# A change to a kernel

A Trainium2 kernel in Tile. Each change is traced through the code before it is run; then its result is given, and at the end why.

## The inputs

From the reference program:

~~~python
D_MODEL = 4096
BATCH = 1
SEQ = 256
DEPTH = 1
DEC_BATCH = 8
DEC_SEQ = 1
PAST_LEN = 2048
PAGE_SIZE = 128
D_MIX = D_MODEL
A_WIDTH = D_MIX // 4
A_HEADS = 8
A_HEAD_DIM = A_WIDTH // A_HEADS
A_PATTERNS = ((128, 1), (512, 4), (2048, 16))
A_WIN_MAX = 2048
B_WIDTH = D_MIX // 4
B_POOLS = (2, 4, 8, 16)
B_GROUPS = 4
B_GROUP_W = B_WIDTH // B_GROUPS
B_BUF = 15
C_WIDTH = D_MIX // 2
C_HEADS = 16
C_HEAD_DIM = C_WIDTH // C_HEADS
C_CONV = 4
C_CHUNK = 64
IN_SPLITS = (A_WIDTH, A_WIDTH, A_WIDTH, A_WIDTH, B_WIDTH, B_WIDTH,
             C_WIDTH, C_WIDTH, C_WIDTH, C_WIDTH, C_HEADS, C_HEADS)
D_IN = 4 * A_WIDTH + 2 * B_WIDTH + 4 * C_WIDTH + 2 * C_HEADS
RMS_EPS = 1e-6
kernel_name = 'hybrid_dilated_pool_gdn_step'
_drawn_inputs = setup_inputs
def setup_inputs(seed: int = 0) -> dict:
    key = jax.random.key(seed)
    ks = jax.random.split(key, 18)
    f32 = jnp.float32
    a_buf = min(A_WIN_MAX, PAST_LEN)
    def nrm(k, shape, scale=1.0):
        return jax.random.normal(k, shape, f32) * scale
    return {
        'x_prompt': nrm(ks[0], (BATCH, SEQ, D_MODEL)),
        'x_sample': nrm(ks[1], (DEC_BATCH, DEC_SEQ, D_MODEL)),
        'cache_win_k': nrm(ks[2], (DEPTH, DEC_BATCH, a_buf, A_HEADS, A_HEAD_DIM)),
        'cache_win_v': nrm(ks[3], (DEPTH, DEC_BATCH, a_buf, A_HEADS, A_HEAD_DIM)),
        'state_pool': nrm(ks[4], (DEPTH, DEC_BATCH, B_BUF, B_WIDTH)),
        'state_conv': nrm(ks[5], (DEPTH, DEC_BATCH, C_CONV - 1, 3 * C_WIDTH)),
        'state_delta': nrm(ks[6], (DEPTH, DEC_BATCH, C_HEADS, C_HEAD_DIM, C_HEAD_DIM), 0.1),
        'norm_w': 1.0 + nrm(ks[7], (DEPTH, D_MODEL), 0.02),
        'w_in': nrm(ks[8], (DEPTH, D_MODEL, D_IN), D_MODEL ** -0.5),
        'conv_w': nrm(ks[9], (DEPTH, C_CONV, 3 * C_WIDTH), C_CONV ** -0.5),
        'a_log': jnp.log(jax.random.uniform(ks[10], (DEPTH, C_HEADS), f32, 1.0, 16.0)),
        'dt_bias': nrm(ks[11], (DEPTH, C_HEADS), 0.1),
        'delta_norm_w': 1.0 + nrm(ks[12], (DEPTH, C_HEAD_DIM), 0.02),
        'pool_w': nrm(ks[13], (DEPTH, B_GROUPS, B_GROUP_W, B_GROUP_W), B_GROUP_W ** -0.5),
        'pool_scale': 1.0 + nrm(ks[14], (DEPTH, B_WIDTH), 0.02),
        'w_out': nrm(ks[15], (DEPTH, D_MIX, D_MODEL), D_MIX ** -0.5),
        'final_norm_w': 1.0 + nrm(ks[16], (D_MODEL,), 0.02),
    }
def setup_inputs(seed=0):
    import zlib
    import numpy as np
    out = dict(_drawn_inputs(seed))
    spreads = {}
    factors = {}
    for name, (base, spread) in spreads.items():
        noise = np.random.default_rng([zlib.crc32(name.encode()), seed]).standard_normal(out[name].shape)
        drawn = base * np.exp(spread * noise) if base else spread * noise
        out[name] = jnp.asarray(drawn.astype(out[name].dtype))
    for name, factor in factors.items():
        out[name] = (out[name] * factor).astype(out[name].dtype)
    return out
~~~

## The kernel

This version passes the check below. Parts that the changes do not touch are left out, as marked.

~~~python
import numpy as np
import concourse.bass as bass
import concourse.tile as tile
from concourse import mybir
F32 = mybir.dt.float32
F32R = mybir.dt.float32r
AF = mybir.ActivationFunctionType
ALU = mybir.AluOpType
AX = mybir.AxisListType
P = 128
NP = 256
NB = 8
NT = NP + NB
NK = 32
KC = 8
NCH = NK // KC
AH, CH = 8, 16
# ... lines 18 to 20 left out
N_IN = 113
N_OUT = 32
NEG = -1.0e30
def tile_plan():
    plan = [("ab", 0)] + [("k", h) for h in range(CH)]
# ... lines 26 to 34 left out
class Seg:
    def __init__(self, ap, size):
        self.ap, self.free, self.open, self.size = ap, [(0, size)], True, size
    def take(self, o, n):
        i = next(i for i, f in enumerate(self.free) if f[0] == o)
        size = self.free.pop(i)[1]
# ... lines 41 to 50 left out
        self.free = out
    def empty(self):
        return self.free == [(0, self.size)]
# ... lines 54 to 60 left out
        self.eng, self.fixed, self.each, self.pointer, self.used = eng, fixed, each, pointer, 0.0
# ... lines 62 to 72 left out
class Builder:
    def __init__(self, nc, tc, d, pools):
        self.nc, self.tc, self.d = nc, tc, d
        self.pool, self.r1p, self.xp, self.psp, self.drp = pools
        self.gens, self.evacs = [], []
        self.done = set()
# ... lines 79 to 91 stand in the diff
        self.r1 = [self.r1p.tile([P, 2, NT], F32, tag=f"r1_{h}", name=f"xr{h}") for h in range(CH)]
        arena = self.pool.tile([P, ARENA], F32, name="arena")
# ... lines 94 to 99 stand in the diff
        for s in self.segs:
            if s.open:
                for o, size in s.free:
                    if size >= n and (best is None or size < best[0]):
                        best = (size, s, o)
        if best is None:
            return None
        _, s, o = best
        s.take(o, n)
        return Buf(s, o, n)
    def get(self, n):
        while True:
            b = self.try_alloc(n)
            if b is not None:
                return b
            yield
# ... lines 116 to 128 left out
    def now(self, n):
        b = self.try_alloc(n)
        assert b is not None, ("no room", n)
        return b
    def rel(self, *bufs):
        if self.later:
            self.later.append(lambda: self.rel(*bufs))
            return
        for b in bufs:
            assert b.live
            b.live = False
            b.seg.release(b.off, b.n)
    def bank(self):
        while not self.banks:
            yield
        return self.banks.pop(0)
    def relb(self, *bs):
        if self.later:
            self.later.append(lambda: self.relb(*bs))
            return
# ... lines 149 to 154 stand in the diff
            yield
    def mm(self, out, lhsT, rhs, start=True, stop=True):
        self.later.append(lambda: self.t.matmul(out, lhsT=lhsT, rhs=rhs, start=start, stop=stop))
# ... lines 158 to 160 left out
    def flush(self):
        todo, self.later = self.later, []
        for f in todo:
            f()
    def tt(self, out, a, b, op):
        self.v.tensor_tensor(out=out, in0=a, in1=b, op=op)
    def ts(self, out, a, s1, op0, s2=None, op1=None):
        if op1 is None:
            self.v.tensor_scalar(out=out, in0=a, scalar1=s1, scalar2=None, op0=op0)
        else:
            self.v.tensor_scalar(out=out, in0=a, scalar1=s1, scalar2=s2, op0=op0, op1=op1)
    def stt(self, out, a, s, b, op0, op1, accum=None):
        kw = {} if accum is None else {"accum_out": accum}
        self.v.scalar_tensor_tensor(out=out, in0=a, scalar=s, in1=b, op0=op0, op1=op1, **kw)
    def act(self, out, in_, func, **kw):
        self.s.activation(out=out, in_=in_, func=func, **kw)
# ... lines 177 to 187 left out
        self.ones = take(128)
        self.rstd = take(NT)
        self.nw = take(NK)
        self.fnw = take(NK)
# ... lines 192 to 195 left out
        self.half = take(2)
# ... lines 197 to 200 left out
        self.al = take(2)
# ... lines 202 to 213 left out
    def late_const(self):
# ... lines 215 to 219 left out
        self.cst = [self.now(192) for _ in range(2)]
# ... lines 221 to 224 left out
        for i in range(2):
            g.dma_start(out=self.cst[i].ap, in_=d["scT"][:, i * 192:(i + 1) * 192])
        g.dma_start(out=self.cmask.ap, in_=d["cmask"])
        c = [self.cols.ap[:, i * 32:(i + 1) * 32] for i in range(10)]
        self.gc, self.bt, self.eg, self.neg, self.sse, self.bk2, self.rk, self.kdc, self.gL, self.egl = c
# ... lines 230 to 267 stand in the diff
        which, b, part = j // 128, (j // 16) % 8, j % 16
        n = 2047 * 1024 // 16
        src = self.d["ck" if which == 0 else "cv"][b].rearrange("s c -> (s c)")
        dst = self.d["o_wk" if which == 0 else "o_wv"][b].rearrange("s c -> (s c)")
        self.sy.dma_start(
            out=dst[part * n:(part + 1) * n].rearrange("(r c) -> r c", r=16),
            in_=src[1024 + part * n:1024 + (part + 1) * n].rearrange("(r c) -> r c", r=16),
        )
# ... lines 276 to 309 stand in the diff
        self.act(self.XH[:, k, :], x, AF.Copy, scale=w)
        self.stt(self.XL[:, k, :], x, w, self.XH[:, k, :].bitcast(F32), ALU.mult, ALU.subtract)
    def square_x(self, q):
        if q == 0:
            self.ssum = [self.now(NT), self.now(NT)]
        sq = self.now(4 * NT)
        a = sq.ap.rearrange("p (k n) -> p k n", k=4)
        for i in range(2):
            self.act(a[:, 2 * i:2 * i + 2], self.r1[2 * q + i], AF.Square)
        if q == 0:
            self.v.tensor_reduce(out=self.ssum[0].ap, in_=a.rearrange("p k n -> p n k"), axis=AX.X, op=ALU.add)
        else:
            t = self.now(NT)
            self.v.tensor_reduce(out=t.ap, in_=a.rearrange("p k n -> p n k"), axis=AX.X, op=ALU.add)
            self.tt(self.ssum[q % 2].ap, self.ssum[(q - 1) % 2].ap, t.ap, ALU.add)
            self.rel(t)
        self.rel(sq)
    def x_norm(self):
# ... lines 328 to 333 stand in the diff
    def norm_from(self, ps, out):
        self.act(out, ps, AF.Sqrt, scale=1.0 / (NK * P), bias=self.eps)
        self.v.reciprocal(out=out, in_=out)
# ... lines 337 to 350 stand in the diff
        self.stt(z.ap, th.ap, 1.0, z.ap, ALU.add, ALU.mult)
        self.rel(th)
# ... lines 353 to 357 left out
    def ev_conv(self, kind, h, ps):
        ct = {"q": 0, "k": 16, "v": 32}[kind] + h
        oi = h if kind == "k" else 16 + 2 * h + (kind == "v")
        ci, cj = divmod(oi, 8)
        cst, cstage = self.cst[ci % 2].ap, self.cstage[ci % 2].ap
        e, cb, tb = yield from self.get_all(292, 288, 288)
        z = None
        if kind != "k":
            z = yield from self.get(NT)
# ... lines 367 to 369 left out
        self.g.tensor_copy(out=st[:, :, 0:3],
# ... lines 371 to 383 stand in the diff
        for j in range(1, 4):
            self.stt(c, ext[:, j:j + 288], self.cw[:, ct * 4 + j:ct * 4 + j + 1], c, ALU.mult, ALU.add)
        self.rel(e)
# ... lines 387 to 408 left out
    def ev_ab(self, ps):
        ab = self.now(NT)
# ... lines 411 to 430 stand in the diff
        yield
        one = yield from self.get(128)
        self.v.memset(one.ap, 1.0)
        for t in range(2):
            self.v.tensor_tensor_scan(out=a[0:CH, t * P:(t + 1) * P], data0=one.ap[0:CH],
# ... lines 436 to 439 left out
        self.s_gc = self.drp.tile([CH, NP], F32, name="s_gc")
        self.s_eb = self.drp.tile([2, CH, NB], F32, name="s_eb")
        self.sy.dma_start(out=self.s_gc, in_=a[0:CH, 0:NP])
        self.sy.dma_start(out=self.s_eb[0], in_=a[0:CH, NP:NT])
        self.sy.dma_start(out=self.s_eb[1], in_=a[32:48, NP:NT])
# ... lines 445 to 453 left out
        self.rel(ab)
        self.done.add("gates")
        yield
        self.act(self.eg, self.gc, AF.Exp)
        yield
# ... lines 459 to 465 stand in the diff
            self.stt(D.ap[:, w], gcb.ap[:, w], self.gc[:, 2 * h + t:2 * h + t + 1], self.cmask.ap,
                     ALU.subtract, ALU.min)
        self.act(D.ap, D.ap, AF.Exp)
    def kk(self, h):
# ... lines 470 to 476 stand in the diff
        for t in range(2):
            k = kt[:, t * P:(t + 1) * P]
            self.mm(b[:, t * P:(t + 1) * P], k, k)
        c = slice(2 * h, 2 * h + 2)
        self.g.tensor_copy(out=self.gL[:, c], in_=gcb.ap[:, P - 1::P])
# ... lines 482 to 518 left out
    def invert(self):
# ... lines 520 to 547 left out
        for hb in range(4):
            self.start(self.assemble(hb))
        yield
    def assemble(self, hb):
# ... lines 552 to 555 left out
        c0 = 8 * hb
# ... lines 557 to 571 left out
        self.s.copy(out=xt[96:128], in_=b[96:128, 0:256])
# ... lines 573 to 628 left out
    def sample_worker(self):
        yield from self.wait("stab", *[("E", h) for h in range(CH)])
        bufs = yield from self.get_all(512, 512, 512, 512, 8)
        while self.sample_next < 2 * CH:
            i = self.sample_next
            self.sample_next += 1
            yield from self.sample(i // 2, i % 2, *bufs)
# ... lines 636 to 641 stand in the diff
        E = [kt[:, NT + t * P:NT + (t + 1) * P] for t in range(2)]
# ... lines 643 to 658 left out
        self.mm(b[:, 0:P], E[0], R.ap[:, w[0]])
        for t in range(2):
            self.mm(bq[:, w[t]], kt[:, w[t]], q.ap[:, w[t]])
            self.tr(bq[:, NP + t * P:NP + (t + 1) * P], q.ap[:, w[t]])
# ... lines 663 to 668 stand in the diff
        yield
        self.s.copy(out=S.ap[:, w[0]], in_=b[:, 0:P])
        self.relb(b)
        for t in range(2):
            self.stt(D.ap[:, w[t]], bq[:, w[t]], col(self.bk2, t), D.ap[:, w[t]], ALU.mult, ALU.mult)
# ... lines 674 to 686 left out
        self.s.copy(out=Y.ap[:, w[1]], in_=b[:, 0:P])
# ... lines 688 to 694 left out
        self.sy.dma_start(out=self.d["o_dp"][h], in_=S.ap[:, w[1]])
# ... lines 696 to 725 left out
    def put_mix(self, mt, base, m, c0, c1):
        hi, lo = mt[:, base + c0:base + c1], mt[:, base + NT + c0:base + NT + c1]
        self.s.copy(out=hi, in_=m.ap[:, c0:c1])
        yield
        self.tt(lo, m.ap[:, c0:c1], hi.bitcast(F32), ALU.subtract)
        yield
    def sample_tab(self):
# ... lines 733 to 740 stand in the diff
                         in_=self.kall.rearrange("d (h b) -> d h b", b=NB // 2))
        yield
        b = yield from self.bank()
        self.mm(b[:, 0:1], sqb.ap, self.ones[:, 0:1])
# ... lines 745 to 759 left out
        self.s.copy(out=self.stab.ap, in_=b[:, 0:384])
        self.relb(b)
        self.rel(cb)
        self.done.add("stab")
        yield
# ... lines 765 to 777 stand in the diff
        junk = [jk.ap[:, i * P:(i + 1) * P] for i in range(4)]
        c0 = h * NB + f * n
        hs = slice(c0, c0 + n)
        eg, a1, a2 = (self.stab.ap[:, i * P + c0:i * P + c0 + n] for i in range(3))
# ... lines 782 to 795 left out
        self.sy.dma_start(out=self.d["o_ds"][h, :, f * 512:(f + 1) * 512], in_=Sb.ap)
# ... lines 797 to 802 left out
    def sample_end(self):
# ... lines 804 to 819 left out
        yield from self.wait(*[("g", h) for h in range(CH)])
# ... lines 821 to 854 left out
        self.s.copy(out=vt.ap, in_=b2[:, 0:NP])
# ... lines 856 to 870 left out
        self.s.copy(out=pt.ap, in_=b[:, 0:384])
# ... lines 872 to 890 left out
        self.s.copy(out=t[:, 0:NT], in_=m.ap)
# ... lines 892 to 894 left out
    def attn_s(self, h, rep):
# ... lines 896 to 899 left out
        loads = [("kg", i) for i in range(4)] + [("vg", i) for i in range(4)]
        here = []
        def ahead(n):
            while loads and len(here) < n:
                t = free.pop() if free else self.try_alloc(5 * P)
# ... lines 905 to 919 stand in the diff
        self.rel(rep)
# ... lines 921 to 942 stand in the diff
        self.v.tensor_reduce(out=s.ap[:, 21:22], in_=sc, axis=AX.X, op=ALU.max)
# ... lines 944 to 952 left out
        self.mm(b[:, 0:1], mrow[0:1, 0:128], self.ones[0:1, 0:1])
        yield
        self.act(s.ap[:, 22:23], b[:, 0:1], AF.Copy, scale=-SCALE)
        self.relb(b)
# ... lines 957 to 974 stand in the diff
        self.tt(junk[2], junk[2], junk[3], ALU.add)
        self.tt(junk[0], junk[0], junk[1], ALU.add)
        self.tt(junk[0], junk[0], junk[2], ALU.add)
        b = yield from self.bank()
        self.mm(b[:, 0:NB], junk[0], self.ssel)
# ... lines 980 to 986 left out
        self.tt(g.ap[:, NP:NT], s.ap[:, 32:40], g.ap[:, NP:NT], ALU.mult)
        self.rel(jk, s)
        self.nas_run -= 1
        self.have(CH + h, g)
        yield
# ... lines 992 to 998 stand in the diff
        g = t // 2
        w = 2 << g
# ... lines 1001 to 1007 stand in the diff
            nb = (n0, n1)[lv % 2]
            self.tt(nb.ap[:, sh:], cur[:, sh:], cur[:, :NP - sh], ALU.add)
            self.s.copy(out=nb.ap[:, 0:sh], in_=cur[:, 0:sh])
            cur = nb.ap
# ... lines 1012 to 1019 left out
        self.stt(p.ap[:, NP:NT], s8, 1.0 / w, u.ap[:, NP:NT], ALU.mult, ALU.subtract)
        self.rel(n0, n1, f, sp, u)
        self.pu[t] = p
        self.done.add(("pu", t))
        yield
# ... lines 1025 to 1031 stand in the diff
            b = yield from self.bank()
            for ct in range(2):
                self.mm(b[:, 0:NT], pw.ap[:, ct * 256 + dt * P:ct * 256 + (dt + 1) * P], self.pu[2 * g + ct].ap,
# ... lines 1035 to 1038 left out
        for dt in range(2):
# ... lines 1040 to 1043 left out
            self.relb(bs[dt])
            self.have(CH + AH + t, m)
            yield
    def ev_y(self, m, ps):
# ... lines 1048 to 1090 stand in the diff
            v0, s0 = self.v.used, self.s.used
            try:
                next(g)
            except StopIteration:
                (self.evacs if g in self.evacs else self.gens).remove(g)
            cost = (self.v.used - v0, self.s.used - s0)
            self.guess[key] = tuple(max(x, y) for x, y in zip(cost, self.guess.get(key, (0.0, 0.0))))
            for i in range(2):
                self.credit[i] -= cost[i]
            if g in self.gens and max(cost) > .05:
# ... lines 1101 to 1107 stand in the diff
        kind, i = self.plan[m]
        if kind == "ab":
            self.start(self.ev_ab(ps), True)
        elif kind in ("q", "k", "v"):
# ... lines 1112 to 1117 left out
        elif kind in ("g", "ga", "gb"):
# ... lines 1119 to 1139 left out
                if i % 2:
                    self.start(self.pool_g(i // 2))
# ... lines 1142 to 1180 stand in the diff
                    self.start(self.a_tab())
                    self.sy.dma_start(out=self.d["o_po"], in_=self.d["sp"][:, 1:, :])
                    self.sy.dma_start(out=self.d["o_co"], in_=self.d["sc"][:, 1:, :])
                self.step()
            if m >= N_IN:
                if m == N_IN and c == 0:
                    self.mix2 = self.xp.tile([P, CH, 2 * NT], F32R, tag="xl", name="mix2")
# ... lines 1188 to 1194 left out
                guard = 0
                while not all(k in self.mix for k in range(c * KC, (c + 1) * KC)) or (c < 2 and "C" not in self.done):
                    for k in sorted(self.mixf):
                        self.split_mix(k)
                        del self.mixf[k]
                    self.step(True)
                    self.flush()
                    self.forced += 1
                    guard += 1
                    assert guard < 400, (sorted(self.mix), self.done)
                if m == N_IN and c == 3:
                    guard = 0
                    while self.evacs or self.gens:
                        self.step(True)
                        self.flush()
# ... lines 1210 to 1227 stand in the diff
        while self.evacs or self.gens or self.later:
            self.step(True)
            self.flush()
# ... lines 1231 to 1239 stand in the diff
CAP = (1.5, 1.6)
def build_kernel(nc, tc, d):
    with tc.manual_schedule():
        with tc.tile_pool(name="pool", bufs=1) as pool, tc.tile_pool(name="r1p", bufs=1) as r1p, \
                tc.tile_pool(name="xp", bufs=1) as xp, \
                tc.tile_pool(name="psp", bufs=1, space=bass.MemoryType.PSUM) as psp, \
                tc.tile_pool(name="drp", bufs=1, space=bass.MemoryType.DRAM) as drp:
# ... lines 1247 to 1252 left out
def _constants():
# ... lines 1254 to 1267 left out
    sc = np.zeros((NB, 16, 21), np.float32)
# ... lines 1269 to 1281 left out
    return np.concatenate([np.arange(16, 32), np.stack([np.arange(16), np.arange(32, 48)], axis=1).ravel()])
def _rows():
    return np.concatenate([np.arange(1920, 2048), np.arange(1536, 1920, 4), np.arange(0, 1536, 16)])
def _layouts(inp):
    f = {k: np.asarray(v) for k, v in inp.items()}
    a = _constants()
# ... lines 1288 to 1303 stand in the diff
    a["nw"] = f["norm_w"][0].reshape(NK, P).T
    a["fnw"] = f["final_norm_w"].reshape(NK, P).T
    a["cw"] = f["conv_w"][0].reshape(4, 48, P).transpose(2, 1, 0).reshape(P, 192)
    a["al"] = np.stack([f["a_log"][0], f["dt_bias"][0]], axis=1)
# ... lines 1308 to 1311 left out
    for n, src in (("kg", "cache_win_k"), ("vg", "cache_win_v")):
# ... lines 1313 to 1352 left out
~~~

## The check

Each version is built for the chip and then run in the instruction-level simulator with its race detector on. The run must end, and the outputs must be finite and agree with the reference within bounds. A version can fail by a data race, a semaphore race, a deadlock, NaN or inf, wrong values, a read of memory that it has not written, or a refusal by the build. The simulator fills memory that was never written with NaN and refuses most reads of bytes that still belong to an earlier tile. Tile gives a tile its slot at its first write; tiles of one tag take their slots in the order in which the code first writes them, while other ready work may be reordered; a deadlock over slots is found when the kernel is built. The race detector takes semaphore waits and drains, with what follows from them, as order. Queue order serves between TensorE's matmuls and transposes, except in the row-tile case below; on another engine it does not order a compute instruction's write after an earlier compute instruction's read, whatever the distance. It also counts as data races, when nothing orders them, two engines on one PSUM bank and 32-partition quadrant, reads included; two matmuls from different row tiles of one tiling mode into one bank and quadrant; and two Pool instructions in which different Q7 cores both read or both write the same 16 partitions, the cores being counted from each operand's start partition. A wait on an engine's compute instruction covers its earlier compute instructions. Most reads of SBUF or PSUM bytes last written under another tensor's name are refused, padding included.

## Change 1, to the kernel above

~~~diff
--- before.py
+++ after.py
@@ -79,13 +79,15 @@
         self.v = Meter(nc.vector, .07, .00104, .06)
         self.s = Meter(nc.scalar, .2, .00083, .09)
         self.g, self.t, self.sy = nc.gpsimd, nc.tensor, nc.sync
+        self.ld = (nc.sync, nc.scalar, nc.gpsimd)[LDQ]
         self.guess = {}
         self.later = []
         self.credit = [0.0, 0.0]
+        self.tick = 0
     def setup_space(self):
         n = self.n = {}
-        self.H = [self.pool.tile([P, KC * 128], F32R, name=f"wh{i}") for i in range(3)]
-        self.L = [self.pool.tile([P, KC * 128], F32R, name=f"wl{i}") for i in range(3)]
+        self.H = [self.pool.tile([P, KC * 128], F32R, name=f"wh{i}") for i in range(HB)]
+        self.L = [self.pool.tile([P, KC * 128], F32R, name=f"wl{i}") for i in range(HB)]
         self.raw = [self.pool.tile([P, 2 * KC * 128], F32, name=f"raw{i}") for i in range(3)]
         self.XH = self.xp.tile([P, NK, NT], F32R, tag="xh", name="xh")
         self.XL = self.xp.tile([P, NK, NT], F32R, tag="xl", name="xl")
@@ -94,6 +96,8 @@
         self.segs = [Seg(arena, ARENA)]
         self.main_ps = [self.psp.tile([P, 512], F32, name=f"mps{i}") for i in range(3)]
         self.banks = [self.psp.tile([P, 512], F32, name=f"sps{i}") for i in range(5)]
+        self.first_ps = self.main_ps + self.banks[:4]
+        self.banks = self.banks[4:]
         self.mix = {}
     def try_alloc(self, n):
         best = None
@@ -149,6 +153,9 @@
         self.banks.extend(bs)
     def wait(self, *flags):
         while not all(f in self.done for f in flags):
+            yield
+    def due(self, slot):
+        while self.tick < slot + DMA_WAIT:
             yield
     def pause(self, n):
         for _ in range(n):
@@ -230,38 +237,56 @@
     def setup_stream(self):
         self.chunks = []
         self.loads = []
-        groups = [[0, 1, 2]] + [[m] for m in range(3, N_IN)]
-        groups += [[N_IN, N_IN + 1, N_IN + 2]] + [[m] for m in range(N_IN + 3, N_IN + N_OUT)]
-        for gr in groups:
-            if len(gr) > 1:
-                for c in range(NCH):
-                    for m in gr:
-                        self.loads.append((m, c * KC, KC, len(self.chunks)))
-                        self.chunks.append((m, c, len(self.loads) - 1, 0))
+        def add(m, k0, nk, chunk):
+            i = len(self.loads)
+            for j in range(0, nk, chunk):
+                self.chunks.append((m, k0 + j, chunk, i, j))
+            if m < FIRST:
+                place, frees = (i // 2 % 3, i % 2), i - 6
             else:
-                m = gr[0]
-                for half in range(NCH // 2):
-                    self.loads.append((m, 2 * half * KC, 2 * KC, len(self.chunks) + 1))
-                    for j in range(2):
-                        self.chunks.append((m, 2 * half + j, len(self.loads) - 1, j))
+                full = i - self.n_first
+                place, frees = (full % 3, 0), (i - 3 if full >= 3 else self.n_first - 5 + 2 * full)
+            self.loads.append((m, k0, nk, len(self.chunks) - 1, place, frees))
+        for k0, nk in ((0, 4), (4, 4), (8, 8), (16, 8), (24, 8)):
+            for m in range(FIRST):
+                add(m, k0, nk, nk)
+        self.n_first = len(self.loads)
+        self.first_chunks = len(self.chunks)
+        for m in range(FIRST, N_IN):
+            for k0 in range(0, NK, 2 * KC):
+                add(m, k0, 2 * KC, KC)
+        for k0 in range(0, NK, KC):
+            for m in range(N_IN, N_IN + 3):
+                add(m, k0, KC, KC)
+        for m in range(N_IN + 3, N_IN + N_OUT):
+            for k0 in range(0, NK, 2 * KC):
+                add(m, k0, 2 * KC, KC)
         self.next_load = 0
+        self.freed_load = -1
         self.next_copy = 0
         self.n_copy = 256
         self.owed = 0.0
-    def emit_load(self):
-        i = self.next_load
-        if i >= len(self.loads):
-            return
-        self.next_load += 1
-        m, k0, nk, _ = self.loads[i]
-        src = self.d["win"][m] if m < N_IN else self.d["wout"][m - N_IN]
-        self.sy.dma_start(out=self.raw[i % 3][:, :nk * 128], in_=src[:, k0 * 128:(k0 + nk) * 128])
-        if i >= 12:
-            phase = next(x for x, last in enumerate(PHASES) if m < last)
-            self.owed += SHARE[phase] * nk / (2 * KC)
-            while self.owed >= 1.0 and self.next_copy < self.n_copy:
-                self.owed -= 1.0
-                self.emit_copy()
+    def load_place(self, i):
+        slot, half = self.loads[i][4]
+        return self.raw[slot][:, half * KC * 128:]
+    def emit_loads(self, limit=None):
+        while self.next_load < len(self.loads) and self.loads[self.next_load][5] <= self.freed_load:
+            if limit is not None and self.next_load >= limit:
+                return
+            i = self.next_load
+            self.next_load += 1
+            m, k0, nk = self.loads[i][:3]
+            if m == 0:
+                src, w = self.d["wab"], 64
+            else:
+                src, w = (self.d["win"][m - 1] if m < N_IN else self.d["wout"][m - N_IN]), 128
+            self.sy.dma_start(out=self.load_place(i)[:, :nk * w], in_=src[:, k0 * w:(k0 + nk) * w])
+            if i >= self.n_first:
+                phase = next(x for x, last in enumerate(PHASES) if m < last)
+                self.owed += SHARE[phase] * nk / (2 * KC)
+                while self.owed >= 1.0 and self.next_copy < self.n_copy:
+                    self.owed -= 1.0
+                    self.emit_copy()
     def emit_copy(self):
         j = self.next_copy
         self.next_copy += 1
@@ -276,34 +301,52 @@
     def emit_split(self, n):
         if n >= len(self.chunks):
             return
-        m, c, li, j = self.chunks[n]
-        raw = self.raw[li % 3][:, j * KC * 128:(j + 1) * KC * 128]
-        h, l = self.H[n % 3], self.L[n % 3]
+        m, _, nk, li, j = self.chunks[n]
+        h, l = self.H[n % HB], self.L[n % HB]
+        if m == 0:
+            raw = self.load_place(li)[:, j * 64:(j + nk) * 64].rearrange("p (k c) -> p k c", c=64)
+            hl = h[:, :nk * 128].rearrange("p (k c) -> p k c", c=128)
+            h, l = hl[:, :, 0:64], hl[:, :, 64:128]
+        else:
+            raw = self.load_place(li)[:, j * 128:(j + nk) * 128]
+            h, l = h[:, :nk * 128], l[:, :nk * 128]
         self.s.copy(out=h, in_=raw)
         self.v.tensor_tensor(out=l, in0=raw, in1=h.bitcast(F32), op=ALU.subtract)
         if self.loads[li][3] == n:
-            self.emit_load()
+            self.freed_load = li
+            self.emit_loads()
     def rhs(self, m, k):
         if m < N_IN:
             return self.XH[:, k, :], self.XL[:, k, :]
         t = self.mix[k]
         return t[:, 0:NT], t[:, NT:2 * NT]
+    def main_bank(self, m):
+        if m < 7:
+            return self.first_ps[m], None
+        return self.main_ps[m % 3], (m - 7 + 1 if m < 9 else 0 if m == 9 else m - 3)
     def emit_main(self, n):
-        m, c, _, _ = self.chunks[n]
-        ps = self.main_ps[m % 3][:, :NT]
-        h, l = self.H[n % 3], self.L[n % 3]
-        for i in range(KC):
-            k = c * KC + i
+        m, k0, nk, _, _ = self.chunks[n]
+        ps = self.main_bank(m)[0][:, :NT]
+        h, l = self.H[n % HB], self.L[n % HB]
+        for i in range(nk):
+            k = k0 + i
             if i == PE_AT:
                 self.flush()
             xh, xl = self.rhs(m, k)
             w = slice(i * 128, (i + 1) * 128)
+            if m == 0:
+                last = k == NK - 1
+                if last:
+                    self.t.matmul(ps[0:64], lhsT=h[:, i * 128:i * 128 + 64], rhs=xl, start=False, stop=False)
+                self.t.matmul(ps, lhsT=h[:, w], rhs=xh, start=(k == 0), stop=last)
+                if not last:
+                    self.t.matmul(ps[0:64], lhsT=h[:, i * 128:i * 128 + 64], rhs=xl, start=False, stop=False)
+                continue
             self.t.matmul(ps, lhsT=h[:, w], rhs=xh, start=(k == 0), stop=False)
             self.t.matmul(ps, lhsT=h[:, w], rhs=xl, start=False, stop=False)
             self.t.matmul(ps, lhsT=l[:, w], rhs=xh, start=False, stop=(k == NK - 1))
-    def load_x(self, r):
-        for h in range(4 * r, 4 * r + 4):
-            self.sy.dma_start(out=self.r1[h], in_=self.d["xT"][:, 2 * h:2 * h + 2, :])
+    def load_x(self, h):
+        self.sy.dma_start(out=self.r1[h], in_=self.d["xT"][:, 2 * h:2 * h + 2, :])
     def split_x(self, k):
         x = self.r1[k // 2][:, k % 2, :]
         w = self.nw[:, k:k + 1]
@@ -328,6 +371,7 @@
         b = self.banks.pop(0)
         self.mm(b[:, :NT], self.ones, self.ssum[1].ap)
         self.flush()
+        self.credit = [-3.0, -2.0]
         self.norm_from(b[:, :NT], self.rstd)
         self.relb(b)
         self.rel(*self.ssum)
@@ -337,14 +381,14 @@
     def ev_plain(self, kind, i, ps):
         z = yield from self.get(NT)
         self.tt(z.ap, ps, self.rstd, ALU.mult)
-        self.emptied += 1
+        self.empt.add(self.owner[id(ps)])
         self.z[kind, i] = z
         self.done.add((kind, i))
         yield
     def ev_gate(self, kind, i, ps):
         z, th = yield from self.get_all(NT, NT)
         self.stt(z.ap, ps, 0.5, self.rstd, ALU.mult, ALU.mult)
-        self.emptied += 1
+        self.empt.add(self.owner[id(ps)])
         yield
         self.act(th.ap, z.ap, AF.Tanh)
         yield
@@ -371,13 +415,13 @@
                            in_=cst[:, cj * 24:(cj + 1) * 24].rearrange("p (b j) -> p b j", j=3))
         self.tt(ext[:, 3:259], ps[:, 0:NP], self.rstd[:, 0:NP], ALU.mult)
         self.tt(st[:, :, 3], ps[:, NP:NT], self.rstd[:, NP:NT], ALU.mult)
-        self.emptied += 1
+        self.empt.add(self.owner[id(ps)])
         self.g.tensor_copy(out=cstage[:, cj * 11:cj * 11 + 3], in_=ext[:, 256:259])
         self.g.tensor_copy(out=cstage[:, cj * 11 + 3:cj * 11 + 11], in_=st[:, :, 3])
         if cj == 7:
             self.sy.dma_start(out=self.d["o_cv"][:, ci * 88:(ci + 1) * 88], in_=cstage)
             if ci + 2 < 6:
-                self.sy.dma_start(out=cst, in_=self.d["scT"][:, (ci + 2) * 192:(ci + 3) * 192])
+                self.ld.dma_start(out=cst, in_=self.d["scT"][:, (ci + 2) * 192:(ci + 3) * 192])
         yield
         c = cb.ap
         self.act(c, ext[:, 0:288], AF.Copy, scale=self.cw[:, ct * 4:ct * 4 + 1])
@@ -411,20 +455,24 @@
         wk = self.now(3 * NT)
         a = ab.ap
         x, w, e = (wk.ap[0:CH, i * NT:(i + 1) * NT] for i in range(3))
-        self.g.memset(a, 0.0)
         al = self.al
-        self.act(al[0:CH, 0:1], al[0:CH, 0:1], AF.Exp)
-        self.ts(al[0:CH, 0:1], al[0:CH, 0:1], -1.0, ALU.mult)
-        self.tt(x, ps[0:CH], self.rstd[0:CH], ALU.mult)
-        self.tt(a[32:48], ps[32:48], self.rstd[32:48], ALU.mult)
-        self.emptied += 1
-        yield
+        self.s.copy(out=a[0:64], in_=ps[64:128])
+        self.tt(a[0:64], a[0:64], ps[0:64], ALU.add)
+        self.tt(x, a[0:CH], self.rstd[0:CH], ALU.mult)
+        self.tt(a[32:48], a[32:48], self.rstd[32:48], ALU.mult)
+        self.empt.add(self.owner[id(ps)])
         self.ts(x, x, al[0:CH, 1:2], ALU.add)
         self.stt(w, x, -1.0, x, ALU.mult, ALU.max)
+        yield
+        self.act(al[0:CH, 0:1], al[0:CH, 0:1], AF.Exp)
         self.act(a[32:48], a[32:48], AF.Tanh, scale=0.5)
         self.act(e, w, AF.Exp, scale=-1.0)
+        self.s.used += 1.3
+        yield
         self.act(e, e, AF.Ln, bias=1.0)
-        yield
+        self.s.used += 2.6
+        yield
+        self.ts(al[0:CH, 0:1], al[0:CH, 0:1], -1.0, ALU.mult)
         self.ts(a[32:48], a[32:48], 0.5, ALU.mult, 0.5, ALU.add)
         self.stt(x, x, 0.0, e, ALU.max, ALU.add)
         self.ts(x, x, al[0:CH, 0:1], ALU.mult)
@@ -459,7 +507,7 @@
         self.ts(self.neg, self.eg, -1.0, ALU.mult)
         yield
     def load_decay(self, h, gcb):
-        self.sy.dma_start(out=gcb.ap, in_=self.s_gc[h:h + 1, :].to_broadcast([P, NP]))
+        self.ld.dma_start(out=gcb.ap, in_=self.s_gc[h:h + 1, :].to_broadcast([P, NP]))
     def decay(self, h, gcb, D):
         for t in range(2):
             w = slice(t * P, (t + 1) * P)
@@ -470,7 +518,7 @@
         yield from self.wait("gates")
         gcb, D = yield from self.get_all(NP, NP)
         self.load_decay(h, gcb)
-        yield from self.pause(DMA_WAIT)
+        yield from self.due(self.tick)
         self.decay(h, gcb, D)
         kt = self.kt[h]
         b = yield from self.bank()
@@ -636,6 +684,7 @@
         self.rel(*bufs)
     def delta(self, h, R, kd, D, o, S, X, sq):
         self.load_decay(h, X)
+        asked = self.tick
         yield from self.wait(("q", h), ("v", h), ("E", h))
         kt = self.kt[h]
         q, v = self.z["q", h], self.z["v", h]
@@ -663,6 +712,7 @@
         yield
         self.s.copy(out=Y.ap[:, w[0]], in_=b[:, 0:P])
         self.relb(b)
+        yield from self.due(asked)
         self.decay(h, X, D)
         b = yield from self.bank()
         self.mm(b[:, 0:P], kd.ap[:, w[0]], Y.ap[:, w[0]])
@@ -733,8 +783,8 @@
         sqb, cb = yield from self.get_all(128, 16)
         self.tt(sqb.ap, self.kall, self.kall, ALU.mult)
         c = cb.ap
-        self.sy.dma_start(out=c[:, 0:1], in_=self.s_eb[0].rearrange("h b -> (h b)").unsqueeze(1))
-        self.sy.dma_start(out=c[:, 1:2], in_=self.s_eb[1].rearrange("h b -> (h b)").unsqueeze(1))
+        self.ld.dma_start(out=c[:, 0:1], in_=self.s_eb[0].rearrange("h b -> (h b)").unsqueeze(1))
+        self.ld.dma_start(out=c[:, 1:2], in_=self.s_eb[1].rearrange("h b -> (h b)").unsqueeze(1))
         self.s_k = self.drp.tile([CH, 2, P, NB // 2], F32, name="s_k")
         self.s_q = self.drp.tile([CH, 2, P, NB // 2], F32, name="s_q")
         self.sy.dma_start(out=self.s_k.rearrange("h f d b -> d (h f) b"),
@@ -765,13 +815,13 @@
     def sample(self, h, f, Sb, kb, qb, jk, sm):
         yield from self.wait(("q", h), ("v", h))
         n = NB // 2
-        self.sy.dma_start(out=Sb.ap, in_=self.d["sdT"][h, :, f * 512:(f + 1) * 512])
-        self.sy.dma_start(out=kb.ap, in_=self.s_k[h, f:f + 1].rearrange("f d b -> f (d b)").to_broadcast([P, 512]))
+        self.ld.dma_start(out=Sb.ap, in_=self.d["sdT"][h, :, f * 512:(f + 1) * 512])
+        self.ld.dma_start(out=kb.ap, in_=self.s_k[h, f:f + 1].rearrange("f d b -> f (d b)").to_broadcast([P, 512]))
         if f == 0:
             self.sy.dma_start(out=self.s_q[h].rearrange("f d b -> d f b"),
                              in_=self.qall[:, h * NB:(h + 1) * NB].rearrange("d (f b) -> d f b", f=2))
-        self.sy.dma_start(out=qb.ap, in_=self.s_q[h, f:f + 1].rearrange("f d b -> f (d b)").to_broadcast([P, 512]))
-        yield from self.pause(DMA_WAIT)
+        self.ld.dma_start(out=qb.ap, in_=self.s_q[h, f:f + 1].rearrange("f d b -> f (d b)").to_broadcast([P, 512]))
+        yield from self.due(self.tick)
         S = Sb.ap.rearrange("p (b k) -> p b k", b=n)
         k = kb.ap.rearrange("p (k b) -> p b k", b=n)
         q = qb.ap.rearrange("p (k b) -> p b k", b=n)
@@ -905,15 +955,15 @@
                 if t is None:
                     return
                 name, i = loads.pop(0)
-                self.sy.dma_start(out=t.ap, in_=self.d[name][h, :, i * 5 * P:(i + 1) * 5 * P])
-                here.append(t)
+                self.ld.dma_start(out=t.ap, in_=self.d[name][h, :, i * 5 * P:(i + 1) * 5 * P])
+                here.append((t, self.tick))
         qkv, s, jk, t0 = yield from self.get_all(384, 184, 512, 5 * P)
         free = [t0]
-        ahead(2)
+        ahead(AHEAD)
         b = yield from self.bank()
         for i in range(3):
             self.tr(b[:, i * P:(i + 1) * P], rep.ap[:, i * P:(i + 1) * P])
-        ahead(2)
+        ahead(AHEAD)
         yield
         self.s.copy(out=qkv.ap, in_=b[:, 0:384])
         self.relb(b)
@@ -921,22 +971,22 @@
         for name, i in (("o_wk", 1), ("o_wv", 2)):
             self.sy.dma_start(out=self.d[name][:, 2047, h * P:(h + 1) * P],
                              in_=qkv.ap[0:P:16, i * P:(i + 1) * P])
-        ahead(2)
+        ahead(AHEAD)
         yield
         junk = [jk.ap[:, i * P:(i + 1) * P] for i in range(4)]
         qr, kr, vr = (qkv.ap[:, i * P:(i + 1) * P] for i in range(3))
         sc = s.ap[:, 0:21]
         mrow = s.ap[:, 48:184]
         for c in range(4):
-            while not here:
-                ahead(2)
+            while not here or self.tick < here[0][1] + DMA_WAIT:
+                ahead(AHEAD)
                 yield
             for j in range(5):
                 r = 5 * c + j
-                self.stt(junk[r % 4], here[0].ap[:, j * P:(j + 1) * P], 1.0, qr, ALU.mult, ALU.mult,
+                self.stt(junk[r % 4], here[0][0].ap[:, j * P:(j + 1) * P], 1.0, qr, ALU.mult, ALU.mult,
                          accum=sc[:, r:r + 1])
-            free.append(here.pop(0))
-            ahead(2)
+            free.append(here.pop(0)[0])
+            ahead(AHEAD)
             yield
         self.stt(junk[0], kr, 1.0, qr, ALU.mult, ALU.mult, accum=sc[:, 20:21])
         self.tt(sc, sc, self.sbias, ALU.add)
@@ -957,18 +1007,18 @@
         self.act(sc, sc, AF.Exp, scale=SCALE, bias=s.ap[:, 22:23], accum_out=s.ap[:, 23:24])
         yield
         for c in range(4):
-            while not here:
-                ahead(2)
+            while not here or self.tick < here[0][1] + DMA_WAIT:
+                ahead(AHEAD)
                 yield
             for j in range(5):
                 r = 5 * c + j
-                src, p = here[0].ap[:, j * P:(j + 1) * P], sc[:, r:r + 1]
+                src, p = here[0][0].ap[:, j * P:(j + 1) * P], sc[:, r:r + 1]
                 if r < 4:
                     self.ts(junk[r], src, p, ALU.mult)
                 else:
                     self.stt(junk[r % 4], src, p, junk[r % 4], ALU.mult, ALU.add)
-            free.append(here.pop(0))
-            ahead(2)
+            free.append(here.pop(0)[0])
+            ahead(AHEAD)
             yield
         self.stt(junk[0], vr, sc[:, 20:21], junk[0], ALU.mult, ALU.add)
         self.rel(qkv, *free)
@@ -992,7 +1042,7 @@
     def a_tab(self):
         yield from self.wait(("g", 13))
         self.abias = yield from self.get(384)
-        self.sy.dma_start(out=self.abias.ap, in_=self.d["abias"])
+        self.ld.dma_start(out=self.abias.ap, in_=self.d["abias"])
         yield from self.pause(2)
         self.done.add("atab")
     def pool_u(self, t):
@@ -1001,7 +1051,7 @@
         u = self.z["u", t]
         self.sy.dma_start(out=self.d["o_u"][t], in_=u.ap)
         sp, p, f, n0, n1 = yield from self.get_all(120, NT, 32, NP, NP)
-        self.sy.dma_start(out=sp.ap, in_=self.d["spT"][:, t * 120:(t + 1) * 120])
+        self.ld.dma_start(out=sp.ap, in_=self.d["spT"][:, t * 120:(t + 1) * 120])
         cur = u.ap[:, 0:NP]
         for lv in range(g + 1):
             sh = 1 << lv
@@ -1025,7 +1075,7 @@
     def pool_g(self, g):
         yield from self.wait(("u", 2 * g + 1))
         pw = yield from self.get(512)
-        self.sy.dma_start(out=pw.ap, in_=self.d["pw"][:, g * 512:(g + 1) * 512])
+        self.ld.dma_start(out=pw.ap, in_=self.d["pw"][:, g * 512:(g + 1) * 512])
         yield from self.wait(("pu", 2 * g), ("pu", 2 * g + 1))
         bs = []
         for dt in range(2):
@@ -1048,43 +1098,55 @@
         if m == 0:
             self.y = self.xp.tile([P, NK, NT], F32, tag="xh", name="y")
             self.acc = [self.now(NT), self.now(NT)]
+            self.last = self.now(NT)
         y = self.y[:, m, :]
         self.tt(y, ps, self.xr[m // 4 % 2].ap[:, m % 4 * NT:(m % 4 + 1) * NT], ALU.add)
-        self.emptied += 1
-        yield
-        sq = yield from self.get(NT)
-        self.act(sq.ap if m else self.acc[0].ap, y, AF.Square)
-        yield
-        if m:
+        self.empt.add(self.owner[id(ps)])
+        yield
+        if m == N_OUT - 1:
+            self.act(self.last.ap, y, AF.Square)
+        elif m == 0:
+            self.act(self.acc[0].ap, y, AF.Square)
+        else:
+            sq = yield from self.get(NT)
+            self.act(sq.ap, y, AF.Square)
+        self.act(y, y, AF.Copy, scale=self.fnw[:, m:m + 1])
+        yield
+        if 0 < m < N_OUT - 1:
             self.tt(self.acc[m % 2].ap, self.acc[(m - 1) % 2].ap, sq.ap, ALU.add)
-        self.rel(sq)
+            self.rel(sq)
         if m % 4 == 3 and m + 5 < N_OUT:
             self.load_res(m // 4 + 2)
         yield
     def load_res(self, i):
-        self.sy.dma_start(out=self.xr[i % 2].ap.rearrange("p (k n) -> p k n", k=4),
+        self.ld.dma_start(out=self.xr[i % 2].ap.rearrange("p (k n) -> p k n", k=4),
                           in_=self.d["xT"][:, 4 * i:4 * i + 4, :])
+    def finish_early(self):
+        self.nb = self.banks.pop(0)
+        self.mm(self.nb[:, :NT], self.ones, self.acc[(N_OUT - 2) % 2].ap, True, False)
+        self.act(self.half[:, 1:2], self.half[:, 1:2], AF.Sqrt)
     def finish(self):
-        b = self.banks.pop(0)
-        self.mm(b[:, :NT], self.ones, self.acc[(N_OUT - 1) % 2].ap)
+        self.mm(self.nb[:, :NT], self.ones, self.last.ap, False, True)
         self.flush()
         rs = self.now(NT)
-        self.norm_from(b[:, :NT], rs.ap)
-        for q in range(8):
-            for i in range(4):
-                m = 4 * q + i
-                self.stt(self.y[:, m, :], self.y[:, m, :], self.fnw[:, m:m + 1], rs.ap, ALU.mult, ALU.mult)
-            self.sy.dma_start(out=self.d["o_y"][:, 4 * q:4 * q + 4, :], in_=self.y[:, 4 * q:4 * q + 4, :])
+        self.norm_from(self.nb[:, :NT], rs.ap)
+        m = 0
+        for n in (1, 2, 3, 4, 4, 4, 5, 5, 4):
+            y = self.y[:, m:m + n, :]
+            self.tt(y, y, rs.ap.unsqueeze(1).to_broadcast([P, n, NT]), ALU.mult)
+            self.sy.dma_start(out=self.d["o_y"][:, m:m + n, :], in_=y)
+            m += n
     def start(self, g, front=False):
         (self.evacs if front else self.gens).append(g)
     def step(self, free=False):
+        self.tick += 1
         for i in range(2):
             self.credit[i] = min(self.credit[i] + RATE[i], CAP[i])
         ran = []
         for g in self.evacs + self.gens:
             key = (g.gi_code, g.gi_frame.f_lineno, g.gi_yieldfrom and g.gi_yieldfrom.gi_frame
                    and g.gi_yieldfrom.gi_frame.f_lineno)
-            need = self.guess.get(key, (0.0, 0.0))
+            need = self.guess.get(key, GUESS)
             if not free and any(need[i] > max(self.credit[i], 0.0) and need[i] > .05
                                 and self.credit[i] < CAP[i] - .01 for i in range(2)):
                 continue
@@ -1101,7 +1163,15 @@
                 ran.append(g)
         self.gens = [g for g in self.gens if g not in ran] + ran
     def tile_done(self, m):
-        ps = self.main_ps[m % 3][:, :NT]
+        ps = self.main_bank(m)[0][:, :NT]
+        self.owner[id(ps)] = m
+        self.keep.append(ps)
+        if 3 <= m < 7:
+            def give():
+                while m not in self.empt:
+                    yield
+                self.relb(self.first_ps[m])
+            self.start(give())
         if m >= N_IN:
             self.start(self.ev_y(m - N_IN, ps), True)
             return
@@ -1142,39 +1212,45 @@
     def build(self):
         self.plan = tile_plan()
         self.z, self.kt, self.pu, self.mixf, self.parts = {}, {}, {}, {}, {}
-        self.nkk = self.ndelta = self.nsample = self.ndone = self.delta_next = self.sample_next = self.emptied = self.forced = self.nattn = self.nadone = self.nas_run = self.ndrun = 0
+        self.nkk = self.ndelta = self.nsample = self.ndone = self.delta_next = self.sample_next = self.forced = self.nattn = self.nadone = self.nas_run = self.ndrun = 0
+        self.owner, self.empt, self.keep = {}, set(), []
         self.setup_space()
         self.setup_const()
         self.setup_stream()
+        self.act(self.half[:, 1:2], self.half[:, 1:2], AF.Copy)
         self.load_x(0)
-        for _ in range(3):
-            self.emit_load()
+        self.emit_loads(1)
         self.load_x(1)
-        for k in range(KC):
-            self.split_x(k)
-            if k == 1:
-                self.emit_split(0)
-            if k == 4:
-                self.emit_split(1)
+        self.emit_loads(3)
+        self.load_x(2)
+        self.emit_loads(4)
+        self.load_x(3)
+        self.emit_loads()
+        self.split_x(0)
+        self.split_x(1)
+        self.emit_split(0)
+        self.split_x(2)
+        self.split_x(3)
+        self.emit_split(1)
+        if HB > 3:
+            self.emit_split(2)
+        next_k, next_q, next_x = 4, 0, 4
         for n in range(len(self.chunks)):
             self.slot = n
-            m, c, _, _ = self.chunks[n]
-            if n < 12:
-                r, i = divmod(n, 3)
-                if r < 3:
-                    if i == 2 and r < 2:
-                        self.load_x(r + 2)
-                    for k in range((3, 3, 2)[i]):
-                        self.split_x((r + 1) * KC + 3 * i + k)
-                if n >= 3:
-                    r, i = (n - 3) // 3, (n - 3) % 3
-                    if i < 2:
-                        self.square_x(2 * r + i)
-                if n == 11:
-                    self.square_x(6)
-                    self.square_x(7)
+            m, c = self.chunks[n][0], self.chunks[n][1] // KC
+            if n < self.first_chunks:
+                r, i = divmod(n, FIRST)
+                for _ in range(X_LOADS[r][i]):
+                    self.load_x(next_x)
+                    next_x += 1
+                for _ in range(X_SPLITS[r][i]):
+                    self.split_x(next_k)
+                    next_k += 1
+                for _ in range(X_SQUARES[r][i]):
+                    self.square_x(next_q)
+                    next_q += 1
             else:
-                if n == 12:
+                if n == self.first_chunks:
                     self.x_norm()
                     self.late_const()
                     self.dg = self.now(1024)
@@ -1210,18 +1286,27 @@
                         self.forced += 1
                         guard += 1
                         assert guard < 400
-            if c == 0:
+            before = self.main_bank(m)[1]
+            if c == 0 and before is not None:
                 guard = 0
-                while self.emptied < m - 2:
+                while before not in self.empt:
                     self.step(True)
                     self.flush()
                     self.forced += 1
                     guard += 1
-                    assert guard < 400, '\n'.join(str((g.gi_code.co_name,g.gi_frame.f_lineno,g.gi_frame.f_locals.get('h',g.gi_frame.f_locals.get('hb')),g.gi_yieldfrom and g.gi_yieldfrom.gi_code.co_name)) for g in self.gens)+str((self.slot,self.plan[m] if m<113 else m,len(self.banks)))+str([(q.size,q.open,q.free) for q in self.segs])
+                    assert guard < 400
+            if n == len(self.chunks) - 1:
+                guard = 0
+                while self.evacs or self.gens or self.later:
+                    self.step(True)
+                    self.flush()
+                    guard += 1
+                    assert guard < 400
+                self.finish_early()
             self.emit_main(n)
             if c == NCH - 1:
                 self.tile_done(m)
-            self.emit_split(n + 2)
+            self.emit_split(n + HB - 1)
         while self.next_copy < self.n_copy:
             self.emit_copy()
         guard = 0
@@ -1231,9 +1316,18 @@
             guard += 1
             assert guard < 400
         self.finish()
+_SHAPES = dict(win=(112, P, 4096), wab=(P, 2048))
 ARENA = 13824
-DMA_WAIT = 3
+DMA_WAIT = 4
+LDQ = 0
+AHEAD = 2
+GUESS = (0.5, 0.4)
 PE_AT = 7
+HB = 3
+FIRST = 6
+X_LOADS = ((1, 1, 1, 1, 0, 0), (1, 1, 1, 1, 0, 0), (1, 1, 1, 1, 0, 0), (0,) * 6, (0,) * 6)
+X_SPLITS = ((1, 1, 1, 1, 0, 0), (2, 2, 2, 1, 1, 0), (2, 2, 2, 1, 1, 0), (2, 2, 2, 1, 1, 0), (0,) * 6)
+X_SQUARES = ((0,) * 6, (0,) * 6, (0, 0, 0, 0, 1, 1), (0, 0, 0, 1, 1, 0), (1, 1, 1, 1, 0, 0))
 PHASES = (17, 65, 97, 113, 143, 145)
 SHARE = (1.4, 0.6, 0.5, 1.0, 1.5, 0.0)
 RATE = (1.45, 1.5)
@@ -1288,16 +1382,18 @@
     x = np.concatenate([f["x_prompt"][0], f["x_sample"][:, 0]], axis=0)
     a["xT"] = x.T.reshape(NK, P, NT).transpose(1, 0, 2)
     w = f["w_in"][0]
-    win = np.zeros((N_IN, P, NK, P), np.float32)
+    win = np.empty((N_IN - 1, P, NK, P), np.float32)
     wr = w.reshape(NK, P, -1).transpose(1, 0, 2)
     for m, (kind, i) in enumerate(tile_plan()):
         if kind == "ab":
-            win[m, :, :, 0:16] = wr[:, :, 14336:14352]
-            win[m, :, :, 32:48] = wr[:, :, 14352:14368]
+            wab = np.zeros((P, NK, 64), np.float32)
+            wab[:, :, 0:16] = wr[:, :, 14336:14352]
+            wab[:, :, 32:48] = wr[:, :, 14352:14368]
         else:
             c0 = COL0[kind] + i * P
-            win[m] = wr[:, :, c0:c0 + P]
-    a["win"] = win.reshape(N_IN, P, NK * P)
+            win[m - 1] = wr[:, :, c0:c0 + P]
+    a["wab"] = wab.reshape(P, NK * 64)
+    a["win"] = win.reshape(N_IN - 1, P, NK * P)
     wo = f["w_out"][0].reshape(NK, P, N_OUT, P)
     order = np.concatenate([np.arange(16, 32), np.arange(0, 8), np.arange(8, 16)])
     a["wout"] = wo[order].transpose(2, 1, 0, 3).reshape(N_OUT, P, NK * P)
~~~

### Trace

1. The hunks in order.
- `self.ld` is `nc.sync` (`LDQ = 0`), so every `self.ld` hunk keeps its queue. `tick` and `due` only delay tracing.
- `H` and `L` stay three each (`HB = 3`).
- `first_ps` is 3 main banks plus `sps0..3`; the free list keeps `sps4`.
- `setup_stream`, `load_place`, `emit_loads`: `raw` slots and halves, the `frees` index, new input `wab`.
- `emit_split`: tile 0 packs hi and lo into `H`.
- `main_bank`, `emit_main`: bank choice, 64-column matmuls into `ps[0:64]`.
- `load_x` loads one `r1` tile; `x_norm` sets credit.
- `emptied` becomes `empt`/`owner`.
- `ev_ab`: memset removed, PSUM halves summed, `al` ops moved.
- `attn_s`: `here` holds ticks.
- `ev_y`, `finish_early`, `finish`: `last`, `nb`, `fnw` applied early.
- `step`, `tile_done` (`give`), `build`: schedule.
- Constants and layouts: `win` has 112 tiles, `wab` is (128, 2048).

2. Loads. `n_first` = 5×6 = 30 and `first_chunks` = 30. Load i<30 goes to slot i//2%3, half i%2, and frees i−6: load 6 reuses (0,0) after load 0. Loads 24..29 sit in (0,0),(0,1),(1,0),(1,1),(2,0),(2,1). Load 30 (full=0, slot 0, 2048 columns) has frees 25, load 31 has 27, load 32 has 29, load 33 has i−3 = 30. Each full load is traced after both halves of its slot were split. A half load is at most 8×128 = 1024 columns, which fits. Is a load always emitted before its split? Loads 0–5 have negative frees and go out in `build`; `freed_load = li` then releases the next: the split of chunk 25 emits load 30, and chunk 30 is split at n=28. `wab` reads reach column (24+8)×64 = 2048, its width.

3. `H` rotation. `emit_split(n + 2)` follows `emit_main(n)` and overwrites the tile of chunk n−1, already traced. Chunks 0 and 1 are split beforehand. For m=0 the hi copy fills columns 0:64 and the subtract fills 64:128 of each 128 block of `H`, so `h[:, w]` is fully written for i<nk.

4. x schedule. `X_LOADS` sums to 12, plus 4 initial: 16 tiles. `X_SPLITS` sums to 4+8+8+8 = 28, plus 4: 32. Round 1 (k 4..7) has them from round 0; round 2 (8..15) from round 1; round 4 (24..31) from round 3. Round 0: n=0 loads r1[4], splits k=4 (r1[2]); k=7 needs r1[3], loaded. Round 1: loads r1[8..11], splits 8..15 from r1[4..7]. Round 3 splits 24..31 from r1[12..15], loaded in round 2. Squares: 2+2+4 = 8; q=1 reads r1[2,3], q=7 reads r1[14,15]; the sum ends in `ssum[1]`, which `x_norm` reads.

5. `c = k0 // KC`: k0=0 and 4 both give c=0, where `before` is None for m<7. `c == NCH - 1` holds only for k0=24, so `tile_done` runs once per tile.

6. Banks. m=6 uses `first_ps[6]` = sps3. m=7 uses main 1 with before=1, m=8 main 2 with before=2, m=9 main 0 with before=0, m=10 main 1 with before=7. `give` hands sps0..3 over after tiles 3..6 are in `empt`. `x_norm` pops sps4 at n=30, before the first `step` of the build, so the list holds it. `owner` is set before the evacuation starts and `keep` holds the ids. In the output phase m=113,114,115 need 110,111,112, as before.

7. Tile 0 accumulation. k=0: full matmul with `start=True` writes 128 partitions: rows 0:64 get Whi·xh, rows 64:128 get Wlo·xh. Then `ps[0:64]` accumulates Whi·xl with `start=False`; the bits of these columns are set in all four quadrants. At k=31 the half matmul precedes the full one carrying `stop`. All use 128 contraction rows, so no different row tiles meet; the Trainium skill, "TensorE: Matmul & The Clock Gate", states that matmuls start and end in program order. The sum of both halves is the three-term product. Whether a 64-column float32r stationary operand builds: "PSUM — Partial Sum Buffer" in the Trainium skill mentions float32r matmuls forcing a full column group, with only the written quadrants affected, and names no refusal. The question stays open.

8. `ev_ab`. `self.s.copy(out=a[0:64], in_=ps[64:128])` reads quadrants 2,3 and moves 64 partitions down; legality of that shift: the Trainium skill does not say. `self.tt(a[0:64], a[0:64], ps[0:64], ALU.add)` has one PSUM input, both starting at 0, and waits on the copy through `a`. Rows 0:64 are written; padding columns of `wab` are zero. Later two-SBUF-input ops start equal (0/0, 32/32). The removed memset also covered `a[64:128]`. Does a later line read it? The printed reads are `a[0:CH]` and `a[32:48]`; lines 436–439 and 445–453 are left out. `empt.add` follows both PSUM reads. `al[:,0:1]` gets Exp, then ×−1, before `self.ts(x, x, al[0:CH, 0:1], ALU.mult)`; `al[:,1:2]` is untouched. When `ev_ab` first runs relative to `rstd`: it is started at n=24, stepping begins in the else branch after `x_norm` at n=30, so `rstd` is written first.

9. `half`. `self.act(self.half[:, 1:2], self.half[:, 1:2], AF.Copy)` is a new read directly after `setup_const`. Who writes column 1? `self.half = take(2)` is printed, its writer is in left-out lines. In `finish_early`, Sqrt overwrites the same column after all generators are drained, so no printed later reader depends on it; `norm_from` uses `self.eps`.

10. `ev_y`. ScalarE squares `y`, then rescales `y` in place: a write after a read on one engine, on one tile whose accesses Tile tracks. Squares come from unscaled y, as the norm requires. m=0 writes acc[0]; m=1 writes acc[1] = acc[0]+sq; m=30 writes acc[0]. m=31 writes `last`. Order of the adds across generators: each add follows the square one resume later, with `evacs` in start order; for m=113..115 `tile_done` fires on consecutive chunks. Can m=1's add precede m=0's square under credit gating? The key is code and line, so both share `need`; the older generator is offered first with the larger credit and stays ahead. `load_res(m//4+2)` at m=3 follows y-adds 0..3 as before.

11. Finish. At the last chunk everything is drained, so acc[30%2=0] is complete. `finish_early` pops `nb` and queues the `start=True` matmul, flushed at i=7 of the last `emit_main` into a different bank than main_ps[144%3=0]. `finish` accumulates `last` with `start=False` on set bits. Group sizes 1+2+3+4+4+4+5+5+4 = 32 cover `o_y`. The broadcast is a zero step on a free dim, both inputs at partition 0. y×fnw×rs equals the old product. `last` adds 264 arena words through `now`; `dg = self.now(1024)` now competes with nothing earlier.

12. `attn_s`: `tick` rises in every `step`, forced ones included, so `due` ends within 4 steps, below the guards of 400. Layout: `win[m - 1]` is written for m=1..112 and read the same way.

13. Weighing. No fault follows from the printed lines. The riskiest new access is the shared bank of tile 0, closed by the `start=(k == 0)` full matmul coming first and by the add depending on the copy through `a[0:64]`. Residual risks, ranked: a build refusal of the 64-column float32r matmul or the shifted copy; an unwritten read of `half[:, 1:2]` or `a[64:128]` in unseen lines; arena pressure under the new schedule. The forecast is a pass.

Verdict before the run: it passes the check (chance of passing: 66 in 100).

### Result

The version read memory that it had not written, or went out of bounds.

~~~text
RuntimeError: Attempt to read data for psum tensor sps0_102 (id: 4) accessed memory that's partially uninitialized
~~~

## Trying a fix

The message says that a read of `sps0` found bytes no instruction had written; 102 and 4 are the tensor's suffix and id, not sizes. The likely order: `mm` and `tr` only append to `self.later`, and a generator yields once before it reads its bank. `build` calls `self.step()`, then may enter the loop on `before not in self.empt`, whose `self.step(True)` comes before its `self.flush()`. The reader, for instance `in_=b[:, 0:384]` in `sample_tab`, is then traced before its writers. Tile 3 wrote only columns 0:264 of `sps0`. `GUESS` and the credit of -3.0 and -2.0 hold evacuations back, so that loop can run where it did not. The repair must put a flush between any two steps. The mix loop, the `N_IN` drain and the last-chunk drain share the slip, so the top of `step` mends all.

~~~diff
--- before.py
+++ after.py
@@ -1140,4 +1140,5 @@
         (self.evacs if front else self.gens).append(g)
     def step(self, free=False):
+        self.flush()
         self.tick += 1
         for i in range(2):
~~~

Every resume now comes after the matmuls queued by the previous one, whichever loop calls `step`. In the ordinary path `emit_main` has already emptied `self.later`, so nothing moves there. In a forced loop the flush comes one step earlier, at a place where that loop flushes anyway, and deferred releases come no later. The risk is that the uninitialized read lies in a left-out line of another kind, or that this fault hid one in `ev_ab` or in space. Chance of passing: 62 in 100.

The patched version passed the check.

The pass confirms that a flush was missing between two steps. It does not show which loop or reader met the message, nor tests the loops apart; the patched version was not run on a chip. The patch cures the fault and keeps the change. In the ordinary slot it should trace nothing new. The last-chunk drain shares the order, but the printed `ev_y` queues no matmul.

## Why change 1 failed

A queued matmul must be traced before its generator resumes to read the result, so a flush must separate two steps when the first left something queued. The rule comes from the code: `mm` defers and the generators rely on it. The passing kernel had the same order under `while self.emptied < m - 2`; likely its schedule never entered that loop with such a reader pending (not run). A chip would be harmed: the early read would take stale PSUM contents.

The trace in hindsight. Step 11 touched the deferral of `mm` ("flushed at i=7 of the last `emit_main`"), but only for the matmul of `finish_early`; no step asked it of the generators. Step 6 checked the `before` values ("m=7 uses main 1 with before=1") but not what the loop waiting on them does. Step 12 checked forced steps only against "the guards of 400". Step 1 noted that "`x_norm` sets credit", and no step followed the effect on the schedule: with `GUESS`, the vector credit of −1.55 at n=30 and −0.1 at n=31 holds new work back. Step 13's "No fault follows from the printed lines" was therefore false, and step 11's remark on `dg` has no support. The residual risks of step 13 (64-column matmul, shifted copy, `half[:, 1:2]`, `a[64:128]`) stand unchanged in the patched version; the build and the simulator accepted them there, so none of them is the fault reported here.

To carry over. Where matmuls are queued and traced only at a flush, and a change adds or retimes a loop that resumes generators, check that nothing a generator relies on is still queued when it is resumed. Where each generator reads only the results of its own queued matmuls and yields before it reads them, as here, a flush between every two consecutive steps ensures that; the pair easily missed is the ordinary step and the first forced one.
